# A change to a kernel

A Trainium2 kernel in raw Bass. Each change is traced through the code before it is run; then its result is given, and at the end why.

## The inputs

From the reference program:

~~~python
D_MODEL = 1024
BATCH = 1
SEQ = 512
DEPTH = 1
RET_HEADS = 4
RET_DK = 64
RET_DV = 128
RET_CHUNK = 128
DSA_HEADS = 8
DSA_KV_HEADS = 2
DSA_HD = 64
IDX_HEADS = 8
IDX_HD = 64
TOPK_MAX = 256
Q_BLOCK = 128
N_EXPERTS = 32
TOP_K = 4
D_EXPERT = D_MODEL
SWIGLU_LIMIT = 7.0
SWIGLU_ALPHA = 1.702
MOE_BLOCK = 128
EPS = 1e-6
RET_W = RET_HEADS * RET_DV
DSA_W = DSA_HEADS * DSA_HD
MIX_W = RET_W + DSA_W
IN_SPLITS = (RET_HEADS * RET_DK,
             RET_HEADS * RET_DK,
             RET_W,
             RET_W,
             DSA_HEADS * DSA_HD,
             DSA_KV_HEADS * DSA_HD,
             DSA_KV_HEADS * DSA_HD,
             IDX_HEADS * IDX_HD,
             IDX_HD,
             IDX_HEADS)
IN_COLS = sum(IN_SPLITS)
kernel_name = 'hybrid_retention_dsa_moe_layer'
_drawn_inputs = setup_inputs
def setup_inputs(seed: int = 0) -> dict:
    key = jax.random.key(seed)
    ks = jax.random.split(key, 16)
    f32 = jnp.float32
    def nrm(k, shape, scale):
        return jax.random.normal(k, shape, f32) * scale
    return {
        'x': nrm(ks[0], (BATCH, SEQ, D_MODEL), 1.0),
        'c': nrm(ks[1], (BATCH, D_MODEL), 1.0),
        'ada_w': nrm(ks[2], (DEPTH, D_MODEL, 6 * D_MODEL), 0.5 * D_MODEL ** -0.5),
        'ada_b': nrm(ks[3], (DEPTH, 6 * D_MODEL), 0.02),
        'norm1_g': 1.0 + nrm(ks[4], (DEPTH, D_MODEL), 0.02),
        'w_in': nrm(ks[5], (DEPTH, D_MODEL, IN_COLS), D_MODEL ** -0.5),
        'mix_scale': 1.0 + nrm(ks[6], (DEPTH, MIX_W), 0.02),
        'w_o': nrm(ks[7], (DEPTH, MIX_W, D_MODEL), MIX_W ** -0.5),
        'norm2_g': 1.0 + nrm(ks[8], (DEPTH, D_MODEL), 0.02),
        'router_w': nrm(ks[9], (DEPTH, D_MODEL, N_EXPERTS), D_MODEL ** -0.5),
        'router_b': nrm(ks[10], (DEPTH, N_EXPERTS), 0.01),
        'w_gu': nrm(ks[11], (DEPTH, N_EXPERTS, D_MODEL, 2 * D_EXPERT), D_MODEL ** -0.5),
        'b_gu': nrm(ks[12], (DEPTH, N_EXPERTS, 2 * D_EXPERT), 0.01),
        'w_down': nrm(ks[13], (DEPTH, N_EXPERTS, D_EXPERT, D_MODEL), D_EXPERT ** -0.5),
        'b_down': nrm(ks[14], (DEPTH, N_EXPERTS, D_MODEL), 0.01),
        'final_g': 1.0 + nrm(ks[15], (D_MODEL,), 0.02),
    }
def setup_inputs(seed=0):
    import zlib
    import numpy as np
    out = dict(_drawn_inputs(seed))
    spreads = {}
    factors = {'norm1_g': 3.105,
     'mix_scale': 6.937,
     'norm2_g': 11.527,
     'router_b': 21.462,
     'b_gu': 43.538,
     'b_down': 180.167,
     'final_g': 22.802}
    for name, (base, spread) in spreads.items():
        noise = np.random.default_rng([zlib.crc32(name.encode()), seed]).standard_normal(out[name].shape)
        drawn = base * np.exp(spread * noise) if base else spread * noise
        out[name] = __import__('jax').numpy.asarray(drawn.astype(out[name].dtype))
    for name, factor in factors.items():
        out[name] = (out[name] * factor).astype(out[name].dtype)
    return out
~~~

## The kernel

This version passes the check below. Parts that the changes do not touch are left out, as marked.

~~~python
import math
from contextlib import ExitStack
import numpy as np
import concourse.bass as bass
from concourse import mybir
ALU = mybir.AluOpType
ACT = mybir.ActivationFunctionType
AX = mybir.AxisListType
F32 = mybir.dt.float32
F32R = mybir.dt.float32r
BF16 = mybir.dt.bfloat16
I32 = mybir.dt.int32
U32 = mybir.dt.uint32
P = 128
D = 1024
S = 512
T = S // P
# ... lines 18 to 20 left out
AH, AG, HD = 8, 2, 64
IH = 8
N_SEL = min(256, S // 4)
E = 32
K = 4
# ... lines 26 to 32 left out
MASKED, TAKEN = -1.0e38, -3.0e38
# ... lines 34 to 42 left out
GU, DN = 8, 4
CHUNKS = GU + DN
PARTS = 4
HALF = SLOT // 2
AHEAD = 4
# ... lines 48 to 60 left out
A_RV = A_M0 + 1
# ... lines 62 to 77 left out
def build(nc, x, c, ada_w, ada_b, norm1_g, w_in, mix_scale, w_o, norm2_g, router_w, router_b,
          w_gu, b_gu, w_down, b_down, final_g, out):
    x = x.rearrange("b s d -> (b s) d")
    out = out.rearrange("b s d -> (b s) d")
    ada_w, w_in, w_o, router_w = ada_w[0], w_in[0], w_o[0], router_w[0]
    w_gu, b_gu, w_down, b_down = w_gu[0], b_gu[0], w_down[0], b_down[0]
# ... lines 84 to 89 stand in the diff
        def sb(name, shape, dt=F32):
            return ctx.enter_context(nc.sbuf_tensor(name, shape, dt))
        def sem(name):
            return ctx.enter_context(nc.semaphore(name))
        banks = ctx.enter_context(nc.psum_tensor("bank", [P, 4096], F32))
        bank = [banks[:, 512 * i:512 * i + 512] for i in range(8)]
        ring = sb("ring", [P, SLOTS * SLOT])
        xs = sb("xs", [P, T, D])
# ... lines 98 to 100 left out
        def view(at, *dims):
            n = int(np.prod(dims))
            assert at + n <= AREA, (at, dims)
            v = area[:, at:at + n]
            if len(dims) == 2:
                v = v.rearrange("p (a b) -> p a b", a=dims[0])
            if len(dims) == 3:
                v = v.rearrange("p (a b c) -> p a b c", a=dims[0], b=dims[1])
            return v
# ... lines 110 to 136 left out
        g_row = view(17408, D)
        tmp = view(7168, 512)
        xn2 = view(0, T, D)
        rw = view(4096, KD, E)
        lgt = view(4352, T, E)
        isq = view(11264, 2 * K, P)
# ... lines 143 to 149 stand in the diff
        ys = view(12288, D)
        sg = view(13312, D)
# ... lines 152 to 167 stand in the diff
        epsc = sb("epsc", [P, 1])
# ... lines 169 to 191 left out
        blk = sb("blk", [P, T * K])
# ... lines 193 to 201 stand in the diff
            w_hi = projecting.enter_context(nc.sbuf_tensor("w_hi", [P, AHEAD, HALF], F32R))
# ... lines 203 to 209 left out
        with ExitStack() as first:
# ... lines 211 to 216 stand in the diff
        x_hi = sb("x_hi", [P, KD, P], F32R)
# ... lines 218 to 234 left out
        hi_ready, lo_ready, chunk_used = sem("hi_ready"), sem("lo_ready"), sem("chunk_used")
# ... lines 236 to 241 left out
        act_full, act_taken = sem("act_full"), sem("act_taken")
        dve_full, dve_taken = sem("dve_full"), sem("dve_taken")
        dve_step, act_step, pool_step = sem("dve_step"), sem("act_step"), sem("pool_step")
# ... lines 245 to 265 left out
        hot_ready = sem("hot_ready")
# ... lines 267 to 280 stand in the diff
        all_scattered = sem("all_scattered")
# ... lines 282 to 319 left out
        class Opening:
            def __init__(self, i):
                self.i, self.n0 = i, CHUNKS * i
            def at(self, c):
                return self.n0 + c
            def raw_slot(self, c):
                return (c + 4) % SLOTS
            def landed(self, c):
                s = self.raw_slot(c)
                return raw_in[s], 16 * ((self.n0 + c + 4) // SLOTS + (1 if s >= 4 else 0))
# ... lines 330 to 332 left out
            def at(self, c):
                return self.i * CHUNKS + (c - DN)
# ... lines 335 to 339 left out
        def rows_of(t):
            rows = ring[:, t * K * D:(t + 1) * K * D] if t < T - 1 else ring_more[:]
# ... lines 342 to 346 left out
        def _(sp):
            sp.dma_start(cs[:], c.rearrange("o (p k) -> p (o k)", p=P)).then_inc(small_in, 16)
            sp.dma_start(vec_in[0:48, :], ada_b.rearrange("o (j p) -> (o j) p", p=P)).then_inc(small_in, 16)
            sp.dma_start(vec_in[48:56, :], norm1_g.rearrange("o (j p) -> (o j) p", p=P)).then_inc(small_in, 16)
            sp.dma_start(vec_in[56:64, :], norm2_g.rearrange("o (j p) -> (o j) p", p=P)).then_inc(small_in, 16)
            sp.dma_start(vec_in[64:72, :], mix_scale.rearrange("o (j p) -> (o j) p", p=P)).then_inc(small_in, 16)
            for t in range(T):
                sp.dma_start(xs[:, t, :], x[t * P:(t + 1) * P, :]).then_inc(x_in[t], 16)
            def load(n, dst, src):
                sp.dma_start(dst, src).then_inc(landed[n % SLOTS], 16)
# ... lines 357 to 360 left out
            def slot_free(n):
                which = SEQUENCE[n]
                if which == "A":
                    sp.wait_ge(ada_used, LOAD_A.index(n) + 1)
                elif which == "B":
                    sp.wait_ge(rest_used, LOAD_B.index(n) + 1)
                elif which == "W":
                    sp.wait_ge(w_lo_ready, 2 * LOAD_W.index(n) + 2)
            def w_in_load(i, n):
                if i == 0:
                    d = wcols(n, 136)
                    sp.dma_start(d[:, :, 0:64], win[:, :, 2816:2880]).then_inc(key_in, 16)
                    sp.dma_start(d[:, :, 64:128], win[:, :, 2816:2880]).then_inc(key_in, 16)
# ... lines 374 to 402 left out
            def gu_chunk(period, c, e):
                s = period.raw_slot(c)
                sp.dma_start(raw(s), w_gu[e, c * P:(c + 1) * P, :]).then_inc(raw_in[s], 16)
            def down_chunk(period, c, q, e):
                s = period.raw_slot(c)
                src = w_down[e, 2 * q * P:(2 * q + 2) * P, :].rearrange("(p k) n -> p k n", k=2)
# ... lines 409 to 417 stand in the diff
                        sp.wait_ge(rest_used, 2 * KD)
                    elif 2 <= c < 5:
                        sp.wait_ge(wo_used, c - 1)
                    elif c == 5:
                        sp.wait_ge(dve_full, D_["o31"] + 1)
                    gu_chunk(period, c, e)
            def steady(i, e, e_before):
                period = Later(i)
# ... lines 426 to 431 stand in the diff
            def closing(i, e_before):
                period = Later(i)
# ... lines 434 to 439 stand in the diff
            closing(E, E - 1)
            sp.wait_ge(tables_ready, 1)
            n_over = sp.value_load(over_i[0:1, 16:17], min_val=0, max_val=OVER)
            with sp.If(n_over > 0):
                e_first = sp.value_load(over_i[0:1, 0:1], min_val=0, max_val=E - 1)
                opening(E, e_first)
                with sp.Fori(E + 1, ITEMS) as i:
                    e = sp.value_load(over_i[0:1, bass.ds(i - E, 1)], min_val=0, max_val=E - 1)
                    e_before = sp.value_load(over_i[0:1, bass.ds(i - (E + 1), 1)], min_val=0, max_val=E - 1)
                    steady(i, e, e_before)
                e_last = sp.value_load(over_i[0:1, OVER - 1:OVER], min_val=0, max_val=E - 1)
                closing(ITEMS, e_last)
            sp.wait_ge(all_scattered, 1)
            for t in range(T):
                sp.dma_start(xs[:, t, :], sum_dram[t * P:(t + 1) * P, :]).then_inc(y_in[t], 16)
            for n in range(2 * T):
                t, cols = n // 2, half_cols(n)
                sp.wait_ge(out_ready, n + 1)
                sp.dma_start(out[t * P:(t + 1) * P, cols], xs[:, t, cols]).then_inc(out_done, 16)
            sp.wait_ge(out_done, 16 * 2 * T)
        @block.gpsimd
        def _(pool):
            steps = [0]
            def done(ins):
                steps[0] += 1
                ins.then_inc(pool_step, 1)
                pool.wait_ge(pool_step, steps[0])
# ... lines 467 to 469 left out
            done(nc.gpsimd.affine_select(out=ident[:], in_=ones[:], compare_op=ALU.is_equal, fill=0.0, base=0,
                                         pattern=[[1, P]], channel_multiplier=-1))
            done(nc.gpsimd.affine_select(out=future[:, 384:512], in_=future[:, 384:512], compare_op=ALU.is_ge,
                                         fill=MASKED, base=0, pattern=[[-1, P]], channel_multiplier=1))
# ... lines 474 to 486 left out
            for g in range(4):
                at = (2 * D, 2 * D + 512, 5 * D, 5 * D + 512)[g]
# ... lines 489 to 491 left out
            nc.gpsimd.iota(decay[:, RH - 1, :], pattern=[[1, S]], base=0, channel_multiplier=-1,
                           allow_small_or_imprecise_dtypes=True).then_inc(decay_raw, 1)
            for h in range(RH):
                pool.wait_ge(decay_raw, 2 + h)
                nc.gpsimd.affine_select(out=decay[:, h, 0:P], in_=decay[:, h, 0:P], compare_op=ALU.is_ge, fill=0.0,
                                        base=0, pattern=[[1, P]], channel_multiplier=-1).then_inc(decay_ready, 1)
            pool.wait_ge(dve_taken, D_RG + T)
            done(nc.gpsimd.affine_select(out=after, in_=ones[:], compare_op=ALU.is_gt, fill=0.0, base=0,
# ... lines 500 to 509 stand in the diff
            nc.gpsimd.memset(flag[0:32, :], 0.0).then_inc(late_consts, 1)
# ... lines 511 to 516 left out
            pool.dma_start(g_row, g_dram[0].partition_broadcast(P)).then_inc(g1_in, 16)
            pool.wait_ge(act_taken, A_MIX + RH)
# ... lines 519 to 527 stand in the diff
            pool.dma_start(fg_row, final_g.partition_broadcast(P)).then_inc(last_rows_in, 16)
            for t in range(T):
# ... lines 530 to 536 left out
            last_sum = pool.to_reg(S + P - 1)
            def gather():
# ... lines 539 to 566 stand in the diff
                                        in_offset=bass.IndirectOffsetOnAxis(ap=sidx[:, 0:1], axis=0),
                                        bounds_check=last_row, oob_is_err=False).then_inc(gate_in, 16)
                pool.sem_clear(sidx_ready)
                pool.wait_ge(y_ready, i + 1)
                if i is not 1:
                    pool.wait_ge(scattered, (i - 1) * 16)
                pool.tensor_copy(aidx.bitcast(I32), add_i[:, before]).then_inc(aidx_ready, 1)
                pool.wait_ge(aidx_ready, 1)
                pool.indirect_dma_start(out=sum_dram,
                                        out_offset=bass.IndirectOffsetOnAxis(ap=aidx[:, 0:1], axis=0),
                                        in_=ys, in_offset=None, bounds_check=last_sum, oob_is_err=True,
# ... lines 578 to 595 stand in the diff
            pool.dma_start(gate_dram.rearrange("(t p k) o -> p t (k o)", t=T, k=K), gates[:]).then_inc(gates_stored, 16)
            pool.wait_ge(gates_stored, 16)
# ... lines 598 to 610 left out
        def _(a):
            steps = [0]
            def done(ins):
                steps[0] += 1
                ins.then_inc(act_step, 1)
                a.wait_ge(act_step, steps[0])
# ... lines 617 to 626 left out
            copy(nmax[:, 0, 0:1], ident[:, 0:1]).then_inc(y_ready, 1)
            nc.scalar.activation(rt[:, 0:T], ss[:, 0:T], ACT.Sqrt, scale=1.0 / D, bias=epsc[:]).then_inc(rms_root, 1)
# ... lines 629 to 633 left out
            copy(vecT[:], abank(j)[:, 0:72]).then_inc(act_taken, 1)
# ... lines 635 to 648 left out
            for k in range(KD):
                j = A_HT + k
                a.wait_ge(act_full, j + 1)
                if k < H_DVE:
                    affine(h_hi[:, k, :], hbank(k)[:], a1[:, k:k + 1], modA[:, k:k + 1]).then_inc(act_taken, 1)
                else:
                    affine(h_whole[k], hbank(k)[:], a1[:, k:k + 1], modA[:, k:k + 1]).then_inc(act_taken, 1)
                    a.wait_ge(act_taken, j + 1)
# ... lines 657 to 659 left out
            def take(j, dst, scale=1.0, src=None):
                a.wait_ge(act_full, j + 1)
                copy(dst, abank(j)[:] if src is None else src, scale).then_inc(act_taken, 1)
# ... lines 663 to 749 left out
            def retention_out(k):
                j = A_MIX + k
                a.wait_ge(act_full, j + 1)
                copy(hT[:, k, :], abank(j)[:], vecT[:, 64 + k:65 + k]).then_inc(act_taken, 1)
# ... lines 754 to 772 left out
            def h2(t):
                for half in range(2):
                    j = A_H2 + 2 * t + half
                    a.wait_ge(act_full, j + 1)
                    for q in range(4):
                        k = 4 * half + q
                        last = affine(hT[:, k, t * P:(t + 1) * P], abank(j)[:, q * P:(q + 1) * P], a2[:, k:k + 1],
                                      modB[:, k:k + 1])
                    last.then_inc(act_taken, 1)
            first = 0
            def hi(period, c):
                a.wait_ge(*period.landed(c))
                if period.i is not first or c >= PARTS:
                    a.wait_ge(chunk_used, period.at(c) - (PARTS - 1))
# ... lines 787 to 797 stand in the diff
            h2(3)
# ... lines 799 to 813 left out
            def glu(i, full):
                a.wait_ge(chunk_used, full)
                nc.scalar.activation(sg, banks[:, 0:1024], ACT.Gelu_apprx_sigmoid).then_inc(glu_ready, 1)
            def opening(i):
                period, after = Opening(i), Later(i + 1)
# ... lines 819 to 824 left out
            def steady(i):
                period, after = Later(i), Later(i + 1)
# ... lines 827 to 841 left out
            a.wait_ge(tables_ready, 1)
# ... lines 843 to 861 left out
        def _(pe):
            def free(j):
                if j >= 3:
                    pe.wait_ge(act_taken, j - 2)
# ... lines 866 to 874 left out
            pe.transpose(abank(A_VEC)[:, 0:72], vec_in, ident[0:72, 0:72]).then_inc(act_full, 1)
# ... lines 876 to 895 left out
            pe.wait_ge(act_taken, A_VEC + 1)
# ... lines 897 to 934 left out
            pe.wait_ge(act_taken, A_IW + 1)
# ... lines 936 to 938 left out
            pe.wait_ge(act_taken, A_IQ + 4)
            for n in range(3 * IH):
                t, h = 1 + n // IH, n % IH
                lo = HD * (h % 2)
                if n >= 4:
                    pe.wait_ge(score_taken, n - 3)
                pe.matmul(bank[3 + n % 4][:, 0:(t + 1) * P], iqT[lo:lo + HD, h // 2, t * P:(t + 1) * P],
                          ikT[lo:lo + HD, 0:(t + 1) * P], start=True, stop=True).then_inc(score_full, 1)
# ... lines 947 to 951 left out
            pe.wait_ge(act_taken, A_AV + 1)
# ... lines 953 to 962 left out
            def by_token(o, h, t):
                pair, rows = slice(h % AHEAD, h % AHEAD + 2), slice(t * P, (t + 1) * P)
# ... lines 965 to 987 left out
            pe.wait_ge(act_taken, A_RV + 2 * T)
            def ret_scores(h):
                lo = HD * (h % 2)
                for m in range(T):
                    j = D_RS + h * T + m
                    dfree(j)
                    pe.matmul(dbank(j)[:, 0:RS_W[m]], rkT[lo:lo + HD, h // 2, m * P:(m + 1) * P],
                              rqT[lo:lo + HD, h // 2, m * P:S], start=True, stop=True).then_inc(dve_full, 1)
# ... lines 996 to 1015 left out
            def logits(i):
                q, t = divmod(i, T)
                for b in range(2):
# ... lines 1019 to 1021 left out
                    lo = HD * b
                    pe.matmul(bank[u % 4][:, 0:(t + 1) * P], aqT[lo:lo + HD, q, t * P:(t + 1) * P],
                              akT[lo:lo + HD, 0:(t + 1) * P], start=True, stop=True).then_inc(logits_full, 1)
# ... lines 1025 to 1051 left out
            pe.wait_ge(act_taken, A_RV + 2 * T)
# ... lines 1053 to 1066 left out
            pe.wait_ge(act_taken, A_MIX + RH)
# ... lines 1068 to 1090 left out
            def router_logits(t):
                pe.wait_ge(act_taken, A_H2 + 2 * t + 2)
# ... lines 1093 to 1135 left out
            def first_rows(t):
                pe.wait_ge(first_ready, t + 1)
                pe.wait_ge(xn2_ready, t + 1)
# ... lines 1139 to 1145 stand in the diff
                        mm = pe.matmul(bank[6 + half][:, q * P:(q + 1) * P], xn2[:, t, k * P:(k + 1) * P],
                                       first_slots[:, t, :], start=False, stop=(t == T - 1 and q == 3))
                    if t == T - 1:
# ... lines 1149 to 1158 stand in the diff
            def table_turned():
                pe.wait_ge(table_in, 1)
                pe.transpose(bank[5][:, 0:P], tabT, ident[:]).then_inc(table_full, 1)
            def table_summed():
                pe.wait_ge(table_in, 2)
                pe.matmul(bank[5][:, P:P + 1], after, flag[:], start=True, stop=True).then_inc(table_full, 1)
# ... lines 1165 to 1171 stand in the diff
                if c == 1:
# ... lines 1173 to 1179 left out
            def x_turn(i, half):
                for q in range(4):
                    k = 4 * half + q
                    mm = pe.transpose(bank[6 + half][:, q * P:(q + 1) * P], xg[:, k * P:(k + 1) * P], ident[:])
                mm.then_inc(xt_full, 1)
            def act_turn(i, half):
                pairs = act.rearrange("p (q f k) -> p q k f", q=DN, k=2)
                pe.wait_ge(xt_taken, i * 2 + (half + 1))
                for q in range(4):
                    mm = pe.transpose(bank[6 + half][:, q * P:(q + 1) * P], pairs[:, 2 * half + q // 2, q % 2, :],
                                      ident[:])
# ... lines 1191 to 1204 stand in the diff
                        cols = slice(b * 512, b * 512 + 512)
                        hi, lo = e_hi[:, c % PARTS, cols], e_lo[c % PARTS][:, cols]
                        pe.matmul(bank[b][:], x_hi[:, c, :], hi, start=False, stop=False)
                        pe.matmul(bank[b][:], x_hi[:, c, :], lo, start=False, stop=False)
                        mm = pe.matmul(bank[b][:], x_lo[:, c, :], hi, start=False, stop=(c == GU - 1))
                    mm.then_inc(chunk_used, 1)
                    if i is 0:
# ... lines 1212 to 1223 stand in the diff
                    pe.wait_ge(lo_ready, period.at(c) + 1)
                    for k in range(2):
                        kk = 2 * n + k
                        for q in range(2):
                            cols = slice(k * D + q * 512, k * D + q * 512 + 512)
                            hi, lo = e_hi[:, c % PARTS, cols], e_lo[c % PARTS][:, cols]
                            pe.matmul(bank[4 + q][:], act_hi[:, kk, :], hi, start=False, stop=False)
                            pe.matmul(bank[4 + q][:], act_hi[:, kk, :], lo, start=False, stop=False)
                            mm = pe.matmul(bank[4 + q][:], act_lo[:, kk, :], hi, start=False, stop=(kk == KD - 1))
                    mm.then_inc(chunk_used, 1)
            def opening(i):
                gate_up(Opening(i))
# ... lines 1236 to 1253 left out
            def closing(i):
                pe.wait_ge(act_ready, i)
# ... lines 1256 to 1262 stand in the diff
                steady(i)
# ... lines 1264 to 1271 left out
        def _(v):
            steps = [0]
            def done(ins):
                steps[0] += 1
                ins.then_inc(dve_step, 1)
                v.wait_ge(dve_step, steps[0])
            tt, ts, stt = nc.vector.tensor_tensor, nc.vector.tensor_scalar, nc.vector.scalar_tensor_tensor
            v.wait_ge(csig_ready, 1)
            tt(sc_c[:], cs[:], csig[:], ALU.mult).then_inc(silu_ready, 1)
            v.wait_ge(rms_root, 1)
            nc.vector.reciprocal(ri[:, 0:T], rt[:, 0:T]).then_inc(rms_inv, 1)
            def w_lo_part(h):
                v.wait_ge(w_hi_ready, h + 1)
                tt(split_half(w_lo, h), w_half(h), split_half(w_hi, h).bitcast(F32),
                   ALU.subtract).then_inc(w_lo_ready, 1)
            v.wait_ge(ada_used, KD)
            nc.vector.tensor_copy(mrow[:, 0, :], bank[0][:]).then_inc(mrow_ready, 1)
            v.wait_ge(act_taken, A_VEC + 1)
# ... lines 1290 to 1297 left out
            for k in range(KD):
                if k == 2:
                    w_lo_part(1)
                if k < H_DVE:
                    v.wait_ge(act_taken, A_HT + k + 1)
                    ts(h_whole[k], hbank(k)[:], a1[:, k:k + 1], modA[:, k:k + 1], ALU.mult,
                       ALU.add).then_inc(h_copied, 1)
# ... lines 1305 to 1307 left out
                tt(h_lo[:, k, :], h_whole[k], h_hi[:, k, :].bitcast(F32), ALU.subtract).then_inc(h_lo_ready, 1)
            for h in range(2, 10):
                w_lo_part(h)
            for n in range(3 * IH):
# ... lines 1312 to 1315 left out
                stt(out=o, in0=rel[:, n % 3, 0:w], scalar=iw[:, t, h:h + 1],
                    in1=future[:, S - w:S] if h == 0 else o, op0=ALU.mult, op1=ALU.add).then_inc(rel_added, 1)
                v.wait_ge(rel_added, n + 1)
            def lo(period, c):
                v.wait_ge(hi_ready, period.at(c) + 1)
                tt(e_lo[c % PARTS][:], raw(period.raw_slot(c)), e_hi[:, c % PARTS, :].bitcast(F32),
                   ALU.subtract).then_inc(lo_ready, 1)
            def x_rest(i):
                for half in range(2):
                    v.wait_ge(xhi_ready, i * 2 + (half + 1))
                    at = slice(4 * half, 4 * half + 4)
                    tt(x_lo[:, at, :], xgT[:, at, :], x_hi[:, at, :].bitcast(F32), ALU.subtract).then_inc(xlo_ready, 1)
            def act_rest(i):
                for half in range(2):
                    v.wait_ge(ahi_ready, i * 2 + (half - 1))
                    at = slice(4 * half, 4 * half + 4)
                    tt(act_lo[:, at, :], bank[6 + half].rearrange("p (k n) -> p k n", k=4),
                       act_hi[:, at, :].bitcast(F32), ALU.subtract).then_inc(alo_ready, 1)
# ... lines 1334 to 1351 left out
            for t in range(T):
                v.wait_ge(rgsig_ready, t + 1)
                tt(rgs[:, t, :], dbank(D_RG + t)[:], rsig[:, t, :], ALU.mult).then_inc(dve_taken, 1)
            def gate_rows():
                v.wait_ge(g_bias_in, 64)
                v.wait_ge(mrow_ready, 3)
                for half in range(2):
                    at = slice(64 * half, 64 * half + 64)
                    tt(g_vals[at, :], mrow[at, half, :], g_vals[at, :], ALU.add).then_inc(g_ready, 1)
# ... lines 1361 to 1383 left out
            def normalised(i):
# ... lines 1385 to 1388 left out
                for b in range(2):
                    p = pr[:, i % 4, b, 0:w]
                    ts(p, p, pinv[:, i % 4, b:b + 1], None, ALU.mult).then_inc(norm_ready, 1)
            v.wait_ge(act_taken, A_M1 + 1)
# ... lines 1393 to 1411 left out
            def residual(t, q):
# ... lines 1413 to 1415 left out
                tt(tmp, dbank(j)[:], g_row[:, q * 512:(q + 1) * 512], ALU.mult).then_inc(dve_taken, 1)
                v.wait_ge(dve_taken, j + 1)
                tt(o, o, tmp, ALU.add).then_inc(x2_ready, 1)
# ... lines 1419 to 1422 left out
            def choose(t):
                j = D_[f"l{t}"]
                v.wait_ge(dve_full, j + 1)
                tt(lgt[:, t, :], dbank(j)[:, 0:E], rb[:], ALU.add).then_inc(dve_taken, 1)
# ... lines 1427 to 1433 left out
                nc.vector.tensor_reduce(hot32[:, t, :], o.rearrange("p k e -> p e k"), AX.X,
                                        ALU.add).then_inc(hot_ready, 1)
            def place(t):
# ... lines 1437 to 1444 left out
                for b in range(2, BLOCKS):
                    done(stt(out=blk[:, c4], in0=rank[:, c4], scalar=float(CAP * b), in1=blk[:, c4], op0=ALU.is_ge,
                             op1=ALU.add))
                done(stt(out=rank[:, c4], in0=blk[:, c4], scalar=-float(CAP), in1=rank[:, c4], op0=ALU.mult,
                         op1=ALU.add))
                done(stt(out=blk[:, c4], in0=blk[:, c4], scalar=float(E), in1=idxf[:, c4], op0=ALU.mult,
                         op1=ALU.add))
# ... lines 1452 to 1454 left out
                tt(isq[:, at:at + K, :], iota_p.unsqueeze(1).broadcast_to((P, K, P)),
                   blk[:, c4].unsqueeze(2).broadcast_to((P, K, P)), ALU.is_equal)
                for k in range(K):
                    n = t * K + k
                    last = ts(isl[:, at + k, :], iota_p, rank[:, n:n + 1], tok4[:, n:n + 1], ALU.is_equal, ALU.mult)
                last.then_inc(places_ready, 1)
            def first_places(t):
# ... lines 1462 to 1502 stand in the diff
            v.wait_ge(dve_full, D_["c3"] + 1)
            first_places(3)
            place(2)
            tt(dgate[:], top8[:, :, 0:K], top8[:, :, 0:1].broadcast_to((P, T, K)), ALU.subtract).then_inc(gate_diff, 1)
            x_rest(0)
            v.wait_ge(xn2_stored, 16 * T)
            lo(Opening(0), 2)
            place(3)
            lo(Opening(0), 3)
# ... lines 1512 to 1514 left out
            def lists(at, end):
                r = slice(at, end)
                done(ts(empty[:, r], dstf[:, r], 0.0, float(8 * S), ALU.is_equal, ALU.mult))
# ... lines 1518 to 1524 left out
            lo(Opening(0), 5)
# ... lines 1526 to 1528 left out
            done(ts(flag[:], pos[:], 0.0, None, ALU.is_gt))
            nc.vector.memset(flag[0:E, :], 0.0).then_inc(table_in, 1)
            lo(Opening(0), 6)
            v.wait_ge(table_full, 2)
            done(nc.vector.tensor_copy(pos[:], bank[5][:, P:P + 1]))
            ts(sel16[:], iota_p[:, 0:16], pos[:, 0:1], flag[:, 0:1], ALU.is_equal, ALU.mult).then_inc(table_in, 1)
            lo(Opening(0), 7)
            v.wait_ge(gate_exp, 1)
            done(nc.vector.tensor_reduce(ss[:, 0:T], gates[:], AX.X, ALU.add))
            done(nc.vector.reciprocal(ri[:, 0:T], ss[:, 0:T]))
# ... lines 1539 to 1545 stand in the diff
            def clip(i, full):
                v.wait_ge(chunk_used, full)
                ts(uc, banks[:, 1024:2048], LIMIT + 1.0, 1.0 - LIMIT, ALU.min, ALU.max).then_inc(up_ready, 1)
# ... lines 1549 to 1552 left out
            def rows_out(i, full):
                v.wait_ge(chunk_used, full)
# ... lines 1555 to 1559 left out
            def opening(i):
                period, after = Opening(i), Later(i + 1)
# ... lines 1562 to 1568 left out
            def steady(i):
                period, after = Later(i), Later(i + 1)
# ... lines 1571 to 1610 left out
def kernel(**inputs):
# ... lines 1612 to 1619 left out
    for i, (shape, dtype) in enumerate(_OUTS):
        args.append(nc.dram_tensor(f"out_{i}", shape, mybir.dt.from_np(np.dtype(dtype)),
                                   kind="ExternalOutput").ap())
# ... lines 1623 to 1625 left out
~~~

## The check

Each version is built for the chip and then run in the instruction-level simulator with its race detector on. The run must end, and the outputs must be finite and agree with the reference within bounds. A version can fail by a data race, a semaphore race, a deadlock, NaN or inf, wrong values, a read of memory that it has not written, or a refusal by the build. The simulator fills memory that was never written with NaN and refuses most reads of bytes that still belong to an earlier tile. The race detector takes semaphore waits and drains, with what follows from them, as order. Queue order serves between TensorE's matmuls and transposes, except in the row-tile case below; on another engine it does not order a compute instruction's write after an earlier compute instruction's read, whatever the distance. It also counts as data races, when nothing orders them, two engines on one PSUM bank and 32-partition quadrant, reads included; two matmuls from different row tiles of one tiling mode into one bank and quadrant; and two Pool instructions in which different Q7 cores both read or both write the same 16 partitions, the cores being counted from each operand's start partition. A wait on an engine's compute instruction covers its earlier compute instructions. Most reads of SBUF or PSUM bytes last written under another tensor's name are refused, padding included.

## Change 1, to the kernel above

~~~diff
--- before.py
+++ after.py
@@ -84,6 +84,8 @@
     xn2_dram = nc.dram_tensor("xn2_rows", (S, D), F32, kind="Internal").ap()
     g_dram = nc.dram_tensor("g_rows", (2, D), F32, kind="Internal").ap()
     sum_dram = nc.dram_tensor("sum_rows", (S + P, D), F32, kind="Internal").ap()
+    bias_g_dram = nc.dram_tensor("bias_g_parts", (4, E, 3, 512), BF16, kind="Internal").ap()
+    bias_d_dram = nc.dram_tensor("bias_d_parts", (4, E, 3, 256), BF16, kind="Internal").ap()
     gate_dram = nc.dram_tensor("gate_rows", (S * K, 1), F32, kind="Internal").ap()
     ctx = ExitStack()
     with ctx:
@@ -143,7 +145,7 @@
         isl = view(12288, 2 * K, P)
         first_slots = view(7680, T, P)
         first_rank = view(8192, T)
-        zeros = view(8256, S)
+        zeros = view(8256, S // 2).bitcast(BF16)
         xg = view(16384, D)
         xgT = view(4608, KD, P)
         uc = view(11264, D)
@@ -152,16 +154,14 @@
         act = view(17408, D)
         g2_row = view(9216, D)
         fg_row = view(10240, D)
-        b_raw = view(11264, 3 * D)
-        b_part = view(14336, 3 * D // 2).bitcast(BF16)[0:96, :]
+        bias_g, bias_d = view(14336, 256).bitcast(BF16), view(14592, 256).bitcast(BF16)
+        ones_b = view(14848, P // 2).bitcast(BF16)
         ident = sb("ident", [P, P])
         ones = sb("ones", [P, P])
         dist = sb("dist", [P, S])
         future = sb("future", [P, S])
         iota_p = dist[:, 0:P]
         after = dist[:, P:2 * P]
-        q_mod = dist[:, 2 * P:2 * P + 96]
-        hot_first = dist[:, 2 * P:2 * P + E]
         vec_in = view(0, P)[0:72, :]
         eid = sb("eid", [P, 1])
         tok4 = sb("tok4", [P, T * K])
@@ -193,9 +193,7 @@
         flag = sb("flag", [P, 1])
         pos = sb("pos", [P, 1])
         sel16 = sb("sel16", [P, 16])
-        hot96 = sb("hot96", [96, 48], BF16)
         over_i = sb("over_i", [1, 17], I32)
-        sel_g, sel_d = sb("sel_g", [96, P], BF16), sb("sel_d", [96, P], BF16)
         gidx = sb("gidx", [P, 1], U32)
         sidx = sb("sidx", [P, 1], U32)
         with ExitStack() as projecting:
@@ -211,6 +209,8 @@
             h_lo = first.enter_context(nc.sbuf_tensor("h_lo", [P, KD, S], F32R))
             h_hi = first.enter_context(nc.sbuf_tensor("h_hi", [P, KD, S], F32R))
         ring_more = sb("ring_more", [P, 2 * SLOT])
+        b_raw = ring_more[:, 0:768]
+        b_part = ring_more[:, 768:768 + 3 * 384].bitcast(BF16).rearrange("p (j n) -> p j n", j=3)
         with ExitStack() as second:
             hT = second.enter_context(nc.sbuf_tensor("hT", [P, KD, S], F32))
             ro = hT[:, 0:4, :].rearrange("p t (h e) -> p t h e", h=RH)
@@ -267,14 +267,12 @@
         places_ready, places_used = sem("places_ready"), sem("places_used")
         table_in, table_full = sem("table_in"), sem("table_full")
         lists_ready = sem("lists_ready")
-        first_ready, hot_table_ready, zeros_ready = (sem("first_ready"), sem("hot_table_ready"),
-                                                     sem("zeros_ready"))
+        first_ready, zeros_ready = sem("first_ready"), sem("zeros_ready")
         gate_diff, gate_exp = sem("gate_diff"), sem("gate_exp")
-        tables_ready, bias_in, bias_ready = sem("tables_ready"), sem("bias_in"), sem("bias_ready")
+        tables_ready, bias_in, bias_stored = sem("tables_ready"), sem("bias_in"), sem("bias_stored")
         gidx_ready, gathered = sem("gidx_ready"), sem("gathered")
         sidx_ready, scattered = sem("sidx_ready"), sem("scattered")
-        sel_g_ready, sel_d_ready = sem("sel_g_ready"), sem("sel_d_ready")
-        g_bias_used, d_bias_used = sem("g_bias_used"), sem("d_bias_used")
+        g_rows_in, d_rows_in = sem("g_rows_in"), sem("d_rows_in")
         xt_full, xt_taken, at_full = sem("xt_full"), sem("xt_taken"), sem("at_full")
         ahi_ready, alo_ready = sem("ahi_ready"), sem("alo_ready")
         up_ready, glu_ready, act_ready, y_ready = sem("up_ready"), sem("glu_ready"), sem("act_ready"), sem("y_ready")
@@ -409,9 +407,23 @@
                 sp.dma_start(raw(s).rearrange("p (k n) -> p k n", k=2), src).then_inc(raw_in[s], 16)
             def raw_free(period, c):
                 sp.wait_ge(lo_ready, period.at(c) - (SLOTS - 1))
+            def up_bias(e):
+                for g in range(4):
+                    sp.dma_start(bias_g[32 * g:32 * g + 3, :], bias_g_dram[g, e, :, :]).then_inc(g_rows_in, 16)
+            def down_bias(e):
+                for g in range(2):
+                    for h in range(2):
+                        sp.dma_start(bias_d[32 * g:32 * g + 3, 256 * h:256 * h + 256],
+                                     bias_d_dram[2 * g + h, e, :, :]).then_inc(d_rows_in, 16)
             def opening(i, e):
                 period = Opening(i)
                 for c in range(GU):
+                    if c == 6:
+                        if i == 0:
+                            sp.wait_ge(bias_stored, 32)
+                        else:
+                            sp.wait_ge(chunk_used, period.at(0) - (CHUNKS - 1))
+                        up_bias(e)
                     if i > 0 or c >= SLOTS:
                         raw_free(period, c)
                     elif c == 0:
@@ -426,6 +438,10 @@
                 for c in range(GU):
                     raw_free(period, c)
                     gu_chunk(period, c, e)
+                    if c == 4:
+                        up_bias(e)
+                    if c == 6:
+                        down_bias(e_before)
                 for q in range(DN):
                     raw_free(period, GU + q)
                     down_chunk(period, GU + q, q, e_before)
@@ -434,6 +450,13 @@
                 for q in range(DN):
                     raw_free(period, q)
                     down_chunk(period, q, q, e_before)
+                sp.wait_ge(chunk_used, period.at(0) - (DN - 1))
+                down_bias(e_before)
+            sp.wait_ge(act_taken, A_RV + 2 * T)
+            for g in range(4):
+                rows = slice(32 * g, 32 * g + 32)
+                sp.dma_start(b_raw[rows, 0:512], b_gu[:, 512 * g:512 * g + 512]).then_inc(bias_in, 16)
+                sp.dma_start(b_raw[rows, 512:768], b_down[:, 256 * g:256 * g + 256]).then_inc(bias_in, 16)
             opening(0, 0)
             with sp.Fori(1, E) as i:
                 steady(i, i, i - 1)
@@ -500,10 +523,6 @@
                                          pattern=[[1, P]], channel_multiplier=-1))
             done(nc.gpsimd.iota(iota_p, pattern=[[1, P]], base=0, channel_multiplier=0,
                                 allow_small_or_imprecise_dtypes=True))
-            done(nc.gpsimd.memset(q_mod, 0.0))
-            for off in (-64, -32, 0, 32, 64, 96):
-                done(nc.gpsimd.affine_select(out=q_mod, in_=q_mod, compare_op=ALU.not_equal, fill=1.0,
-                                             base=off, pattern=[[1, 96]], channel_multiplier=-1))
             done(nc.gpsimd.iota(spare_row, pattern=[[0, 1]], base=S, channel_multiplier=1,
                                 allow_small_or_imprecise_dtypes=True))
             done(nc.gpsimd.memset(gate, 0.0))
@@ -519,9 +538,15 @@
             pool.wait_ge(values_taken, 4)
             pool.dma_start(rw, router_w.rearrange("(k p) e -> p k e", p=P)).then_inc(router_in, 16)
             pool.dma_start(rb[:], router_b[0].partition_broadcast(P)).then_inc(router_in, 16)
+            done(nc.gpsimd.memset(ones_b, 1.0))
+            pool.wait_ge(bias_in, 16 * 8)
+            done(nc.gpsimd.tensor_scalar(b_raw[64:128, 0:512], b_raw[64:128, 0:512], 1.0, None, ALU.add))
             for j in range(3):
-                pool.dma_start(b_raw[32 * j:32 * j + 32, 0:2048], b_gu).then_inc(bias_in, 16)
-                pool.dma_start(b_raw[32 * j:32 * j + 32, 2048:3072], b_down).then_inc(bias_in, 16)
+                done(nc.gpsimd.tensor_copy(b_part[:, j, :], b_raw))
+                if j < 2:
+                    done(nc.gpsimd.tensor_tensor(b_raw, b_raw, b_part[:, j, :], ALU.subtract))
+            pool.dma_start(bias_g_dram.rearrange("g e j n -> (g e) j n"), b_part[:, :, 0:512]).then_inc(bias_stored, 16)
+            pool.dma_start(bias_d_dram.rearrange("g e j n -> (g e) j n"), b_part[:, :, 512:768]).then_inc(bias_stored, 16)
             done(nc.gpsimd.memset(xg, 0.0))
             nc.gpsimd.memset(zeros, 0.0).then_inc(zeros_ready, 1)
             pool.dma_start(g2_row, g_dram[1].partition_broadcast(P)).then_inc(last_rows_in, 16)
@@ -539,28 +564,19 @@
                 pool.indirect_dma_start(out=xg, out_offset=None, in_=xn2_dram,
                                         in_offset=bass.IndirectOffsetOnAxis(ap=gidx[:, 0:1], axis=0),
                                         bounds_check=last_token, oob_is_err=False).then_inc(gathered, 16)
-            def choose_bias(sel, at, ready):
-                pool.tensor_copy(sel[:], hot96[:, at].broadcast_to((96, P))).then_inc(ready, 1)
             done(nc.gpsimd.memset(tok_i[:, 48:56], 0))
             def take_rows(nxt):
                 pool.tensor_copy(gidx[:].bitcast(I32), tok_i[:, nxt]).then_inc(gidx_ready, 1)
                 pool.wait_ge(gidx_ready, 1)
                 gather()
                 pool.sem_clear(gidx_ready)
-            pool.wait_ge(hot_table_ready, 1)
-            choose_bias(sel_g, slice(0, 1), sel_g_ready)
-            choose_bias(sel_d, slice(0, 1), sel_d_ready)
             pool.wait_ge(lists_ready, 1)
             take_rows(slice(1, 2))
-            def bring(i, nxt, after):
-                pool.wait_ge(g_bias_used, i + 1)
-                choose_bias(sel_g, nxt, sel_g_ready)
+            def bring(i, after):
                 pool.wait_ge(xt_full, i * 2 + 4)
                 pool.wait_ge(gathered, i * 16 + 16)
                 take_rows(after)
-            def store(i, before, now):
-                pool.wait_ge(d_bias_used, i)
-                choose_bias(sel_d, now, sel_d_ready)
+            def store(i, before):
                 pool.tensor_copy(sidx[:].bitcast(I32), dst_i[:, before]).then_inc(sidx_ready, 1)
                 pool.wait_ge(sidx_ready, 1)
                 pool.indirect_dma_start(out=gate, out_offset=None, in_=gate_dram,
@@ -578,18 +594,17 @@
                                         compute_op=ALU.add).then_inc(scattered, 16)
                 pool.sem_clear(aidx_ready)
             def opening(i):
-                bring(i, slice(i + 1, i + 2), slice(i + 2, i + 3))
+                bring(i, slice(i + 2, i + 3))
             def steady(i):
                 if i is 1:
-                    bring(1, slice(2, 3), slice(3, 4))
-                    store(1, slice(0, 1), slice(1, 2))
+                    bring(1, slice(3, 4))
+                    store(1, slice(0, 1))
                     return
-                after, nxt = pool.snap(i + 2), pool.snap(i + 1)
-                before, now = pool.snap(i - 1), pool.snap(i + 0)
-                bring(i, bass.ds(nxt, 1), bass.ds(after, 1))
-                store(i, bass.ds(before, 1), bass.ds(now, 1))
+                after, before = pool.snap(i + 2), pool.snap(i - 1)
+                bring(i, bass.ds(after, 1))
+                store(i, bass.ds(before, 1))
             def closing(i):
-                store(i, slice(i - 1, i), slice(i, i + 1))
+                store(i, slice(i - 1, i))
                 pool.wait_ge(scattered, i * 16)
             opening(0)
             pool.wait_ge(gates_ready, 1)
@@ -787,11 +802,11 @@
                 copy(e_hi[:, c % PARTS, :], raw(period.raw_slot(c))).then_inc(hi_ready, 1)
             normal(0)
             normal(1)
-            h2(0)
-            h2(1)
             a.wait_ge(*half_done(W_HALVES - 1))
             hi(Opening(0), 0)
             hi(Opening(0), 1)
+            h2(0)
+            h2(1)
             normal(2)
             h2(2)
             normal(3)
@@ -1139,7 +1154,7 @@
                 if t == 0:
                     pe.wait_ge(zeros_ready, 1)
                     for half in range(2):
-                        pe.matmul(bank[6 + half][:], ident[:], zeros[:], start=True, stop=False)
+                        pe.matmul(bank[6 + half][:], zeros[:, 0:P], zeros[:], start=True, stop=False)
                 for half in range(2):
                     for q in range(4):
                         k = 4 * half + q
@@ -1149,10 +1164,10 @@
                         mm.then_inc(xt_full, 1)
             places(1)
             first_rows(0)
-            first_rows(1)
             router_logits(3)
             counts(2)
             counts(3)
+            first_rows(1)
             first_rows(2)
             first_rows(3)
             places(2)
@@ -1165,7 +1180,6 @@
             def table_chosen():
                 pe.wait_ge(table_in, 3)
                 pe.matmul(bank[4][:, 0:16], tab, sel16[:], start=True, stop=True)
-                pe.matmul(bank[5][0:96, 0:16], q_mod, sel16[:], start=True, stop=True)
                 pe.matmul(bank[4][0:1, 32:48], eid[:], sel16[:], start=True, stop=True)
                 pe.matmul(bank[4][0:1, 48:49], ones[:, 0:1], flag[:], start=True, stop=True).then_inc(table_full, 1)
             def beside_first(c):
@@ -1191,14 +1205,14 @@
                 mm.then_inc(at_full, 1)
             def gate_up(period):
                 i = period.i
-                pe.wait_ge(sel_g_ready, i + 1)
+                pe.wait_ge(g_rows_in, i * 64 + 64)
                 pe.wait_ge(xlo_ready, i * 2 + 2)
                 if i is not 0:
                     pe.wait_ge(up_ready, i)
                     pe.wait_ge(glu_ready, i)
                 for b in range(4):
-                    mm = pe.matmul(bank[b][:], sel_g[:], b_part[:, b * 512:b * 512 + 512], start=True, stop=False)
-                mm.then_inc(g_bias_used, 1)
+                    rows = slice(32 * b, 32 * b + 3)
+                    pe.matmul(bank[b][:], ones_b[rows, :], bias_g[rows, :], start=True, stop=False)
                 for c in range(GU):
                     pe.wait_ge(lo_ready, period.at(c) + 1)
                     for b in range(4):
@@ -1212,12 +1226,11 @@
                         beside_first(c)
             def down(period, c0):
                 i = period.i
-                pe.wait_ge(sel_d_ready, i)
+                pe.wait_ge(d_rows_in, i * 64)
                 pe.wait_ge(y_ready, i)
                 for q in range(2):
-                    mm = pe.matmul(bank[4 + q][:], sel_d[:], b_part[:, 2048 + q * 512:2560 + q * 512], start=True,
-                                   stop=False)
-                mm.then_inc(d_bias_used, 1)
+                    rows = slice(32 * q, 32 * q + 3)
+                    pe.matmul(bank[4 + q][:], ones_b[rows, :], bias_d[rows, :], start=True, stop=False)
                 pe.wait_ge(alo_ready, i * 2)
                 for n in range(DN):
                     c = c0 + n
@@ -1256,7 +1269,6 @@
                 act_turn(i, 0)
                 act_turn(i, 1)
                 down(Later(i), 0)
-            pe.wait_ge(bias_ready, 1)
             opening(0)
             pe.wait_ge(tables_ready, 1)
             with pe.Fori(1, E) as i:
@@ -1462,41 +1474,31 @@
                 done(nc.vector.tensor_copy(first_rank[:, t:t + 1], dbank(D_[f"c{t}"])[:, 0:1]))
                 ts(first_slots[:, t, :], iota_p, first_rank[:, t:t + 1], hot32[:, t, 0:1], ALU.is_equal,
                    ALU.mult).then_inc(first_ready, 1)
-            def bias_parts():
-                v.wait_ge(bias_in, 16 * 6)
-                done(ts(b_raw[0:96, 1024:2048], b_raw[0:96, 1024:2048], 1.0, None, ALU.add))
-                done(nc.vector.tensor_copy(b_part, b_raw[0:96, :]))
-                done(tt(b_raw[0:96, :], b_raw[0:96, :], b_part, ALU.subtract))
-                done(nc.vector.tensor_copy(b_part[32:64, :], b_raw[32:64, :]))
-                done(nc.vector.tensor_copy(b_part[64:96, :], b_raw[64:96, :]))
-                done(tt(b_raw[64:96, :], b_raw[64:96, :], b_part[64:96, :], ALU.subtract))
-                nc.vector.tensor_copy(b_part[64:96, :], b_raw[64:96, :]).then_inc(bias_ready, 1)
             residual(0, 0)
             residual(0, 1)
             inverse(0)
             residual(1, 0)
             residual(1, 1)
             inverse(1)
-            bias_parts()
             v.wait_ge(late_consts, 1)
-            nc.vector.tensor_copy(hot96[:, 0:E], hot_first[0:96, :]).then_inc(hot_table_ready, 1)
             residual(2, 0)
             residual(2, 1)
             choose(0)
             inverse(2)
+            v.wait_ge(bias_stored, 32)
             lo(Opening(0), 0)
             residual(3, 0)
             v.wait_ge(dve_full, D_["c0"] + 1)
             first_places(0)
             place(0)
             choose(1)
+            lo(Opening(0), 1)
             residual(3, 1)
             inverse(3)
             v.wait_ge(dve_full, D_["c1"] + 1)
             first_places(1)
             place(1)
             choose(2)
-            lo(Opening(0), 1)
             choose(3)
             v.wait_ge(dve_full, D_["c2"] + 1)
             first_places(2)
@@ -1539,7 +1541,6 @@
             tt(gates[:], gates[:], ri[:, 0:T].unsqueeze(2).broadcast_to((P, T, K)), ALU.mult).then_inc(gates_ready, 1)
             v.wait_ge(table_full, 3)
             done(nc.vector.tensor_copy(dstf[:, E:48], bank[4][:, 0:16]))
-            done(nc.vector.tensor_copy(hot96[:, E:48], bank[5][0:96, 0:16]))
             done(nc.vector.tensor_copy(over_i[:], bank[4][0:1, 32:49]))
             lists(E, 48).then_inc(tables_ready, 1)
             v.wait_ge(last_rows_in, 32)
~~~

### Trace

1. The diff in order, without judgement.
- DRAM: `bias_g_dram` (4, 32, 3, 512) and `bias_d_dram` (4, 32, 3, 256), bf16.
- Area: `zeros` becomes 512 bf16 in 256 words. `bias_g` is at words 14336-14591, `bias_d` at 14592-14847, `ones_b` at 14848-14911. The old `b_raw`/`b_part`, `q_mod`, `hot_first`, `hot96`, `sel_g`, `sel_d` go. `b_raw` and `b_part` now lie in `ring_more` (768 + 1152 words of 4096).
- Semaphores: `g_rows_in`, `d_rows_in`, `bias_stored` replace the selection and bias-used ones.
- SP: `up_bias`, `down_bias`, their calls in opening, steady and closing, and eight bias loads after `act_taken`.
- Pool: splits biases into three bf16 parts, stores them, and loses `choose_bias`.
- ACT: `h2(0)`, `h2(1)` move after two `hi`.
- PE: bf16 zero matmul, `first_rows(1)` later, three-row bias matmuls into banks 0-3 and 4-5.
- DVE: `bias_parts` goes, a `bias_stored` wait appears, `lo(Opening(0), 1)` is earlier.

2. Are the split and the counts right? Eight loads of 16 meet `pool.wait_ge(bias_in, 16 * 8)`. Group g sits on partitions 32g..32g+31, so columns 1024-2047 of `b_gu` are partitions 64-127, exactly the range that gets `1.0`. Each Pool step ends in `done`, which waits. The two stores bring `bias_stored` to 32, which SP awaits before the first `up_bias`. DRAM indexing (g, e, j, n) matches `(g e) j n`. Bias values come out right.

3. Are the new matmuls legal? `ones_b[32b:32b+3]` and `bias_g[32b:32b+3]` start at 0, 32, 64, 96 with K=3, M=128, N=512, bf16 into fp32. Bank b receives only row tile b in that tiling mode, and bank 4+q only tile q. `start=True` covers all 128 output partitions. `ones_b` is written under a `done` before the stores, hence before `g_rows_in` can reach 64. Nothing to object to.

4. Does removing `bias_ready` or the `sel_g_ready` wait free banks 0-3 too early? `pe.wait_ge(xlo_ready, i * 2 + 2)` stays, and `x_rest(0)` follows every printed DVE read of the c and l banks. `up_ready` and `glu_ready` remain for later trips.

5. Can the reordered opening deadlock? SP waits `A_RV + 2 * T`, produced on ACT before the mix stage. At c=6 it waits `bias_stored`, which hangs on `A_MIX + RH`, `values_taken` and its own loads, not on chunks 6 or 7. `hi` 0 and 1 need raw chunks 0 and 1, issued after `rest_used`. No cycle shows. Whether `e_lo` shares bytes with `ring_more`, and who used area words 14848-14911 earlier, stands in lines left out.

6. What orders `up_bias` after the previous read of `bias_g`? In `Later(i)`, `at(c) = 12i + c - 4`. At c=4 SP has passed `lo_ready >= 12i - 7`, so the rest of chunk 12i-8 exists. That needed its `hi`, which waited `chunk_used >= 12i - 11`. For i=1 this is 1, so chunk 0 is used and the bias matmuls of `gate_up(0)` precede it. For i=2 it is 13, while `gate_up(1)` begins with chunk 8. For i=31 the need is `chunk_used >= 357` and 361 is given. Per the Trainium skill's TensorE page, matmuls finish in program order, so the count witnesses the earlier reads. The restart `opening(E)` waits `chunk_used >= 12E - 11`; `gate_up` of item E-1 starts at 12E-16. All covered.

7. The same question for `bias_d`. Its reader in period i-1 is `down`, whose two bias matmuls stand just before its first chunk. That chunk is c=8: `12(i-1) + 4 = 12i - 8`. The bias matmuls carry no increment now (`d_bias_used` is gone), so the first witness is `chunk_used >= 12i - 7`.
   SP in `steady(i)` issues `down_bias(e_before)` at c=6, having passed `raw_free(period, 6)`: `lo_ready >= 12i + 2 - 7 = 12i - 5`, i.e. chunk 12i-6. Its `hi` waited `chunk_used >= 12i - 6 - 3 = 12i - 9`, which proves only chunk 12i-10.
   - i=1: no earlier reader.
   - i=2: at(6)=26, `lo_ready >= 19`, chunk 18, `chunk_used >= 15`. PE is known to have finished chunks 0-14. `down` of period 1 starts at chunk 16. SP may overwrite `bias_d` with expert 1's rows while PE still owes the read of expert 0's.
   - i=16: known 183, needed 185.
   - i=31: known 363, needed 365.

8. Could another wait close it? PE must run `gate_up` before `down`, since loads and `lo_ready` indices have that order, and `down` is one function with biases first. The ACT and DVE steady bodies are left out, so the possible witnesses are examined by kind. `clip` and `glu` wait for gate-up completion, 12i-8, one short of the need. `rows_out` waits for the whole down product, which itself needs `lo` of chunk 12i-5, so it cannot precede `lo` of 12i-6. `hi` of 12i-5 waits only 12i-8. `act_turn` and `ahi_ready` lie outside `down`, hence before its bias reads or after its chunks. Pool's old `d_bias_used` wait is removed, and SP has no other wait in the loop. In `closing`, by contrast, the explicit `sp.wait_ge(chunk_used, period.at(0) - (DN - 1))` gives 12i-7, exactly the required value.

9. The semaphore view of the same gap: PE's `pe.wait_ge(d_rows_in, i * 64)` for period 1 wants 64, and period 2's four DMAs may add to `d_rows_in` before that wait has passed. The Trainium skill's DMA page warns against two transfers in flight on one semaphore for this reason. On a usual schedule batch 1 landed long before and PE trails `lo` closely, so PE reads first and the batch 2 write is then met as an unordered write after a read. The increment comes only after that write.

10. Remaining places. Pool's `bring` and `store` lose waits only for removed buffers; `bring` keeps `xt_full` and `gathered` before `take_rows`. `hot96` is gone along with its bank 5 matmul and copy. `first_rows(1)` keeps its waits and its order in banks 6 and 7.

11. Weighing: the DMA into `bias_d` against PE's read of it lacks order in every steady period from i=2. That is independent of timing for a detector that follows waits. The paired semaphore race is second, because the data write comes before its increment. A data race is the expected first failure.

Verdict before the run: it fails with a data race (chance of passing: 9 in 100).

### Result

The version passed the check. It also gave the right result on a Trainium2 chip.

## Why change 1 passed

A near version failed with a data race:

~~~text
RaceCondition: Single-core race (core 0)
WRITE(e_lo0_50) without proper synchronization with prior op READ(ring_more) which is Pool instruction #53, but this WRITE is only synchronized with Pool instructions through #39.
Prior Instruction I-770 :  PL TensorCopy wait:S[pool_step]>=21 out=[dt.bfloat16@ring_more_set+3072:[[8192, 128], [1, 768]]] in=[dt.float32@ring_more_set:[[4096, 128], [1, 768]]]  update:S[pool_step]++1
Current Instruction I-5056 : DVE TensorTensor wait:S[hi_ready]>=1 out=[dt.float32r@e_lo0_50_set:[[2048, 128], [1, 2048]]] in=[dt.float32@ring_set+8192:[[12288, 128], [1, 2048]], dt.float32@e_hi_set:[[8192, 128], [1, 2048]]] op=AluOpType.subtract  update:S[lo_ready]++1
~~~

From that version to this one:

~~~diff
--- before.py
+++ after.py
@@ -1486,4 +1486,5 @@
             choose(0)
             inverse(2)
+            v.wait_ge(bias_stored, 32)
             lo(Opening(0), 0)
             residual(3, 0)
~~~

The change moves `b_raw` and `b_part` into `ring_more`. The near version's message shows `e_lo0` sharing those bytes: DVE's `tt(e_lo[c % PARTS][:], ...)` for chunk 0, waiting only for `hi_ready` >= 1, wrote while a Pool TensorCopy reading `ring_more` (#53, the fp32 to bf16 split) was ordered only through #39. The added `v.wait_ge(bias_stored, 32)` before `lo(Opening(0), 0)` closes this. Both stores are issued after every split step's `done`, and 32 means both have completed, so their reads of `b_part` are over too. That semaphore waits count as order is the check's own rule; that the full increment means a DMA has completed is stated by the Trainium skill's DMA page.

The other tight place is `bias_d`. With SLOTS = 6, `raw_free(period, 6)` gives `lo_ready` >= 12i + 2 - 5 = 12i - 3, so `lo` of chunk 12i - 4 is done. Its `hi` waited for `chunk_used` >= 12i - 4 - 3 = 12i - 7. That proves chunk 12i - 8, the first of the previous `down`, finished; the bias matmuls precede it on TensorE, where matmuls complete in program order. The margin is exactly zero, the same count that `closing` waits for explicitly.

The trace in hindsight. Step 7 went wrong: "`lo_ready >= 12i + 2 - 7`" took SLOTS as 8 without deriving it. The printed code and the near version's message fix it at 6: `gu_chunk` loads rows of 2048 words, so SLOT = 2048 (`ring_more` is `2 * SLOT`, standing in for K·D = 4096), and `rows_of` cuts three pieces of 4096 from `ring`, so it holds at least 12288 words, and the message prints exactly 12288 as the row length of `ring_set`. For i=2 the wait is 21, not 19, giving `chunk_used` >= 17, so chunk 16 is finished.

Step 8 built on chunk 12i-6, and step 9's semaphore race falls with it: batch 2 is issued only after PE has passed its wait for 64. The passing version has neither fault. Step 6 carries the same slip; its bounds are 3, 15 and 363 rather than 1, 13 and 361, and its conclusion stands.

Step 1 listed DVE's `bias_stored` wait, but no step asked what it protects; step 5 left the sharing of `e_lo` and `ring_more` open.

To carry over. When a reuse distance depends on a ring's slot count, derive that count from the printed tensor sizes before counting waits. When scratch moves into a buffer whose bytes are reused later, check that the next writer waits for the last scratch reader, store DMAs included.
